# A change to a kernel

A Trainium2 kernel in Tile. Each change is traced through the code before it is run; then its result is given, and at the end why.

## The inputs

From the reference program:

~~~python
D_MODEL = 2048
BATCH = 1
SEQ = 1024
DEPTH = 1
GMLP_CHUNK = 128
GMLP_GROUPS = 4
GMLP_GROUP_DIM = 128
GMLP_WIDTH = GMLP_GROUPS * GMLP_GROUP_DIM
DN_HEADS = 8
DN_HEAD_DIM = 128
DN_WIDTH = DN_HEADS * DN_HEAD_DIM
DN_CONV = 4
DN_CHUNK = 64
XA_HEADS = 4
XA_HEAD_DIM = 128
XA_WIDTH = XA_HEADS * XA_HEAD_DIM
N_MEM = 256
MIX_WIDTH = GMLP_WIDTH + DN_WIDTH + XA_WIDTH
EPS = 1e-6
SEG_WIDTHS = (GMLP_WIDTH, GMLP_WIDTH, GMLP_WIDTH,
              DN_WIDTH, DN_WIDTH, DN_WIDTH, DN_WIDTH, DN_HEADS, DN_HEADS,
              XA_WIDTH, XA_WIDTH)
IN_WIDTH = sum(SEG_WIDTHS)
SPLIT_POINTS = tuple(sum(SEG_WIDTHS[:i + 1]) for i in range(len(SEG_WIDTHS) - 1))
kernel_name = "hybrid_gmlp_gated_deltanet_memxattn_block"
_drawn_inputs = setup_inputs
def setup_inputs(seed: int = 0) -> dict:
    key = jax.random.key(seed)
    ks = jax.random.split(key, 16)
    f32 = jnp.float32
    nrm = lambda k_, shp: jax.random.normal(k_, shp, f32)
    x = nrm(ks[0], (BATCH, SEQ, D_MODEL))
    mem = nrm(ks[1], (BATCH, N_MEM, D_MODEL))
    ln_g = 1.0 + 0.1 * nrm(ks[2], (DEPTH, D_MODEL))
    w_in = nrm(ks[3], (DEPTH, D_MODEL, IN_WIDTH)) * D_MODEL ** -0.5
    gmlp_ln_g = 1.0 + 0.1 * nrm(ks[4], (DEPTH, GMLP_WIDTH))
    gmlp_ln_b = 0.1 * nrm(ks[5], (DEPTH, GMLP_WIDTH))
    gmlp_ws = nrm(ks[6], (DEPTH, GMLP_GROUPS, GMLP_CHUNK, GMLP_CHUNK)) * GMLP_CHUNK ** -0.5
    gmlp_bs = 1.0 + 0.1 * nrm(ks[7], (DEPTH, GMLP_GROUPS, GMLP_CHUNK))
    conv_w = nrm(ks[8], (DEPTH, DN_CONV, 3 * DN_WIDTH)) * DN_CONV ** -0.5
    dn_a_log = jnp.log(jax.random.uniform(ks[9], (DEPTH, DN_HEADS), f32, minval=1.0, maxval=16.0))
    dt = jnp.exp(jax.random.uniform(ks[10], (DEPTH, DN_HEADS), f32,
                                    minval=math.log(1e-3), maxval=math.log(1e-1)))
    dn_dt_bias = dt + jnp.log(-jnp.expm1(-dt))
    dn_norm_g = 1.0 + 0.1 * nrm(ks[11], (DEPTH, DN_HEAD_DIM))
    mem_norm_g = 1.0 + 0.1 * nrm(ks[12], (DEPTH, D_MODEL))
    w_mem_kv = nrm(ks[13], (DEPTH, D_MODEL, 2 * XA_WIDTH)) * D_MODEL ** -0.5
    w_out = nrm(ks[14], (DEPTH, MIX_WIDTH, D_MODEL)) * MIX_WIDTH ** -0.5
    final_g = 1.0 + 0.1 * nrm(ks[15], (D_MODEL,))
    return {"x": x, "mem": mem, "ln_g": ln_g, "w_in": w_in,
            "gmlp_ln_g": gmlp_ln_g, "gmlp_ln_b": gmlp_ln_b, "gmlp_ws": gmlp_ws, "gmlp_bs": gmlp_bs,
            "conv_w": conv_w, "dn_a_log": dn_a_log, "dn_dt_bias": dn_dt_bias, "dn_norm_g": dn_norm_g,
            "mem_norm_g": mem_norm_g, "w_mem_kv": w_mem_kv, "w_out": w_out, "final_g": final_g}
def setup_inputs(seed=0):
    import zlib
    import numpy as np
    out = dict(_drawn_inputs(seed))
    spreads = {}
    factors = {'gmlp_ln_g': 4.471,
     'gmlp_ln_b': 4.129,
     'gmlp_bs': 3.209,
     'mem_norm_g': 8.0,
     'dn_norm_g': 3.029}
    for name, (base, spread) in spreads.items():
        noise = np.random.default_rng([zlib.crc32(name.encode()), seed]).standard_normal(out[name].shape)
        drawn = base * np.exp(spread * noise) if base else spread * noise
        out[name] = __import__('jax').numpy.asarray(drawn.astype(out[name].dtype))
    for name, factor in factors.items():
        out[name] = (out[name] * factor).astype(out[name].dtype)
    return out
~~~

## The kernel

This version passes the check below. Parts that the changes do not touch are left out, as marked.

~~~python
import heapq
import math
from contextlib import ExitStack, contextmanager
import concourse.bass as bass
import concourse.tile as tile
from concourse import mybir
from concourse._compat import with_exitstack
F32 = mybir.dt.float32
F32R = mybir.dt.float32r
AF = mybir.ActivationFunctionType
ALU = mybir.AluOpType
AX = mybir.AxisListType
PSUM = bass.MemoryType.PSUM
DRAM = bass.MemoryType.DRAM
P = 128
# ... lines 16 to 19 left out
HT = 512
NT = HT // P
NMEM = 256
GW, DW, XW = 512, 1024, 512
NG, NH, NX = 4, 8, 4
# ... lines 25 to 37 left out
class Op:
    __slots__ = ("eng", "fn", "args", "kw", "cls", "idx", "cost", "lat", "nbytes", "lock", "n", "succ", "ready", "at",
                 "tab", "lead", "tail")
class Engine:
    def __init__(self, plan, eng, ns):
        self.plan, self.eng, self.ns = plan, eng, ns
    def __getattr__(self, name):
        fn = getattr(self.ns, name)
# ... lines 46 to 56 stand in the diff
        self.seen = {}
        self.heir = {}
        self.users = {}
        self.cls = 5.0
        self.gate = None
        self.bundle = None
# ... lines 63 to 68 left out
    def rank(self, cls):
        old, self.cls = self.cls, cls
        yield
        self.cls = old
# ... lines 73 to 78 left out
    def together(self):
        self.bundle = []
        yield
        self.bundle = None
    def region(self, ap):
        name = ap.tensor.name
        step = list(ap.ap)
# ... lines 86 to 101 left out
        at = {0}
# ... lines 103 to 110 left out
    def add(self, eng, name, fn, args, kw):
        o = Op()
        o.eng, o.fn, o.args, o.kw, o.cls, o.idx = eng, fn, args, kw, self.cls, len(self.ops)
# ... lines 114 to 123 left out
        if self.gate is not None:
            deps.add(self.gate)
        for write, aps in ((False, ins), (True, outs)):
            for ap in aps:
# ... lines 128 to 130 left out
                for e in log:
                    q0, q1, m, w, op = e
                    if p0 < q1 and q0 < p1 and mask & m:
                        if (write or w) and op is not o:
# ... lines 135 to 145 left out
        if eng == "pe" and self.bundle is not None:
# ... lines 147 to 150 left out
        for d in deps:
            if d.lead is not o.lead and o.lead not in d.succ:
# ... lines 153 to 156 left out
    def price(self, o, name, outs, ins):
        out = outs[0]
        n = math.prod(out.shape[1:])
        both = [*outs, *ins]
        psum = any(i.space == PSUM for i in both)
        pointer = any(i.shape[-1] == 1 and math.prod(i.shape[1:]) == 1 for i in ins[1:])
        o.nbytes = o.lock = o.tab = 0
        o.lat = 0.0
        if name == "dma_start":
# ... lines 166 to 179 stand in the diff
            o.cost = (165.0 if psum else 200.0) + 0.82 * n + (105.0 if pointer else 0.0)
            o.cost += 100.0 if "accum_out" in o.kw else 0.0
        elif o.eng == "dve":
            n = max([n] + [math.prod(i.shape[1:]) for i in ins])
            o.cost = (n + 151) / 0.96 + (60.0 if pointer and name == "scalar_tensor_tensor" else 0.0)
            if name == "tensor_scalar" and not psum:
                o.cost = 150.0 + 0.65 * n
            o.lock = not psum and (name.startswith("tensor_") or name == "scalar_tensor_tensor")
            o.lock = o.lock and name != "tensor_reduce"
        else:
            o.lock = 1
            if name in ("memset", "affine_select"):
                o.cost = (100.0 if name == "memset" else 200.0) + 0.83 * n * (1 if name == "memset" else 1.4)
                o.lat = 800.0 if name == "affine_select" else 0.0
            else:
                o.cost = 750.0 + 200.0 * (n - 1) if n < 8 else 200.0 + 2.1 * n
    def run(self, ap):
        n = 1
        for s, k in reversed(list(ap.ap)[ap.space != DRAM :]):
            if k > 1 and s != n:
                break
            n *= k
        return n
    def issue(self):
# ... lines 204 to 208 left out
        for o in self.ops:
            if o.n == 0 and o.lead is o:
                heapq.heappush(soon[o.eng], (0.0, o.idx))
        left = len(self.ops)
        while left:
            best = None
            for e in free:
                if now[e]:
                    t = free[e]
                elif soon[e]:
# ... lines 219 to 221 left out
                if best is None or t < best[0]:
                    best = (t, e)
            t, e = best
            while soon[e] and soon[e][0][0] <= t:
                i = heapq.heappop(soon[e])[1]
                heapq.heappush(now[e], (self.ops[i].cls, i))
            head = self.ops[heapq.heappop(now[e])[1]]
            for o in (head, *head.tail):
# ... lines 230 to 234 left out
                end = t + o.cost
                if o.lock:
                    held[e] = end
                free[e] = end - min(self.OVERLAP[e], 0.5 * o.cost)
                done = end + o.lat
                if o.nbytes:
# ... lines 241 to 279 left out
):
# ... lines 281 to 284 left out
    ps = ctx.enter_context(tc.tile_pool(name="ps", bufs=1, space=PSUM))
    dr = ctx.enter_context(tc.tile_pool(name="dr", bufs=1, space=DRAM))
    R = Plan(nc)
    V, S, G, PE, Q = R.dve, R.act, R.pool, R.pe, R.sp
    rank, behind = R.rank, R.behind
    def C(shape, name, dt=F32):
        return sb.tile(list(shape), dt, name=name, tag=name)[:]
    def DT(shape, name, dt=F32):
        return dr.tile(list(shape), dt, name=name, tag=name)[:]
    class Ring:
        def __init__(self, tag, n, shape, pool=sb, dt=F32):
            self.bufs = [pool.tile(list(shape), dt, name=f"{tag}{i}", tag=f"{tag}{i}")[:] for i in range(n)]
# ... lines 297 to 315 left out
        R.users[t.tensor.name] = []
        R.heir[t.tensor.name] = old.tensor.name
# ... lines 318 to 328 left out
        R.users[t.tensor.name] = []
# ... lines 330 to 336 left out
    ring = {t: Slots(t, 2, [P, HT]) for t in ("kT", "qT", "vs", "kd", "ai")}
# ... lines 338 to 347 left out
    dnr = Ring("dn", 4, [P, HT], pool=ps)
# ... lines 349 to 359 left out
    G.affine_select(out=ident, in_=ident, compare_op=ALU.not_equal, fill=1.0, base=0,
                    pattern=[[-1, P]], channel_multiplier=1)
# ... lines 362 to 373 left out
    def mm(a, lhs, rhs, start, stop, cls=9):
        with rank(cls):
            return PE.matmul(a, lhs, rhs, start=start, stop=stop, skip_group_check=True)
    def triple(a, l, r, start, stop, cls=9):
# ... lines 378 to 394 left out
    states, steps, tblk = C([P, NH * P], "states"), C([P, HT], "steps"), C([P, 2 * NT, 64], "tblk")
    R.users[states.tensor.name] = []
# ... lines 397 to 405 left out
        for sl in parts or kv_parts(k):
            Q.dma_start(kvraw[k % 4][:, sl], w_mem_kv[k * P : (k + 1) * P, sl])
    def load_x(tt, tag, after=(None,) * 4):
# ... lines 409 to 412 left out
    y1 = C([P, 2 * NT, 32], "y1")
    rows = y1.rearrange("p c m -> p (c m)")[:, 0:P]
# ... lines 415 to 442 left out
    def spread_mem(q, parts=(range(4),)):
        h, l = (ring[t](F32R).rearrange("p (k n) -> p k n", k=4) for t in ("gt", "inv"))
        for ks in parts:
            for mt in range(2):
# ... lines 447 to 449 left out
                sl, k4 = slice(mt * P, (mt + 1) * P), slice(ks[0], ks[-1] + 1)
# ... lines 451 to 482 left out
    for k in range(KT):
# ... lines 484 to 494 left out
        for h in range(NX):
            sl = slice(h * P, (h + 1) * P)
            triple(ka[h][:, :NMEM], (hi[:, sl], lo[:, sl]), (mh[:, kk], ml[:, kk]), k == 0, k == KT - 1)
        for mt in range(2):
            sl = slice(mt * P, (mt + 1) * P)
# ... lines 500 to 517 left out
        if k == 7:
# ... lines 519 to 522 left out
            PE.matmul(pt[:, 0:NMEM], ones, dg, start=True, stop=True)
            S.copy(rmb, pt[:, 0:NMEM])
# ... lines 525 to 530 left out
    kv_d = DT([2, NX, P, 2, NMEM], "kvd")
    with rank(1):
        kfs = [t[:, i * NMEM : (i + 1) * NMEM] for t in (ring["xr"](), ring["xr"]()) for i in range(2)]
        for h in range(NX):
            S.copy(kfs[h], ka[h][:, :NMEM])
    for h in range(NX):
        V.tensor_tensor(out=kfs[h], in0=kfs[h], in1=rmb, op=ALU.mult)
    for mt in range(2):
        t = [ring["ai"](F32R) for _ in range(2)]
        S.activation(t[0], va[mt], AF.Copy, scale=rm[mt])
        V.scalar_tensor_tensor(t[1], va[mt], rm[mt], t[0], op0=ALU.mult, op1=ALU.subtract)
# ... lines 542 to 552 left out
    R.gate = kvmark[-1]
    G.affine_select(out=utri, in_=ones, compare_op=ALU.is_ge, fill=0.0, base=0,
                    pattern=[[1, P]], channel_multiplier=-1)
    Q.dma_start(rows[0:96], conv_w.rearrange("k (c p) -> (k c) p", p=P))
    Q.dma_start(rows[96:100], gmlp_ln_g[0].rearrange("(c p) -> c p", p=P))
    Q.dma_start(rows[100:104], gmlp_ln_b[0].rearrange("(c p) -> c p", p=P))
    Q.dma_start(rows[104:105], dn_norm_g)
# ... lines 560 to 565 left out
    pt = dnr()
    PE.transpose(pt[:, 0:105], rows[0:105], ident[0:105, 0:105])
    cw = C([P, 96], "cw")
    col2 = C([P, 9], "col2")
    S.copy(cw, pt[:, 0:96])
    S.copy(col2, pt[:, 96:105])
# ... lines 572 to 574 left out
    R.users[abw.tensor.name] = []
    abv = abw.rearrange("p (k c) -> p k c", c=32)
    G.memset(abv[:, :, 16:32], 0.0)
    V.tensor_copy(abv[:, :, 0:16], abf)
    st = [states[:, h * P : (h + 1) * P] for h in range(NH)]
    R.gate = None
    NJ = NH // 2
# ... lines 582 to 588 stand in the diff
    gv_d = [DT([P, NG, HT], f"gvd{h}") for h in range(2)]
    mix2_d = [[DT([2, P, HT], f"mixd{h}_{k}") for k in range(KT // 2)] for h in range(2)]
    mix_d = [[t[i] for t in ts for i in range(2)] for ts in mix2_d]
    set1 = list(range(NG, NG + NH))
    set2 = list(range(NG)) + list(range(NG + NH, KT))
    hs_d = [DT([NH, P, HT], f"hsd{i}") for i in range(4)]
    s2_d = [[DT([2, P, HT], f"sd{j}_{i}") for i in range(4)] for j in range(NH // 2)]
    s_d = [[t[k] for t in ts] for ts in s2_d for k in range(2)]
    def over(bufs):
        r = Ring("", 0, None)
        r.bufs = bufs
        return r
# ... lines 601 to 605 left out
    def prep1(i):
        tt = NT + i
# ... lines 608 to 610 left out
        for q in range(2):
            a, b, c, d, e = (pieces() for _ in range(5))
# ... lines 613 to 617 left out
            with R.together():
                for u, pair in enumerate(((c, a), (d, b))):
                    for kk in range(4):
                        for n, t in enumerate(pair):
                            g = 2 * n + kk % 2
                            PE.matmul(abp[g * 32 : g * 32 + 32, i * P : (i + 1) * P], abv[:, 4 * q + NH * u + kk],
# ... lines 624 to 632 left out
        with rank(1):
            S.activation(y, y, AF.Silu)
    abts = [C([P, NT, 2 * NH], f"abt{hf}") for hf in range(2)]
    y2 = C([P, 2 * NT, 64], "y2")
    G.memset(y2, 0.0)
    r3, ww = ([steps[:, i * P : (i + 1) * P] for i in two] for two in ((0, 1), (2, 3)))
# ... lines 639 to 645 stand in the diff
        NU = NT * NH
        sc = scs[hf]
        beta, gg, gc, egl, edk, ngb = (sc[:, i] for i in range(6))
        w0, w1, w2, w3, w4, egc = (sc[:, i] for i in range(6, 12))
        abt = abts[hf]
        with rank(1):
            S.activation(beta, abt[:, :, NH:], AF.Tanh, scale=0.5)
            V.tensor_scalar(beta, beta, 1.0, 0.5, op0=ALU.add, op1=ALU.mult)
            V.tensor_tensor(out=w0, in0=abt[:, :, 0:NH], in1=rep(dtb, NT), op=ALU.add)
# ... lines 655 to 666 left out
            V.tensor_tensor(out=gg, in0=w0, in1=rep(nal, NT), op=ALU.mult)
            dp = dnab()
            ggf = gg.rearrange("p t h -> p (t h)")
            PE.matmul(dp[:, 0:NU], utri, ggf, start=True, stop=True)
            PE.matmul(dp[:, NU : 2 * NU], ones, ggf, start=True, stop=True)
            gcf = gc.rearrange("p t h -> p (t h)")
# ... lines 673 to 677 left out
            S.activation(egc, gc, AF.Exp)
            V.tensor_scalar(ngb, egc, -1.0, None, op0=ALU.mult)
            V.tensor_scalar(w0, gc, -1.0, None, op0=ALU.mult)
            tp = dnab()
            PE.transpose(tp[0:NU, 0:P], gcf, ident)
# ... lines 683 to 685 left out
            PE.transpose(tp[0:NU, 0:P], egc.rearrange("p t h -> p (t h)"), ident)
            V.tensor_copy(gr, tp[0:NU, 0:P])
            Q.dma_start(ecs[hf].rearrange("t h p -> (t h) p"), gr)
        for h in range(NH):
            e = tok(ring["E"]())
            Q.dma_start(e, gcs[hf][:, h].partition_broadcast(P))
            G.affine_select(out=e, in_=e, compare_op=ALU.is_ge, fill=NEG, base=0,
                            pattern=[[0, NT], [1, P]], channel_multiplier=-1)
            for tt in range(NT):
# ... lines 695 to 697 left out
    def to_tokens(*pairs):
        with R.together():
            for src, tp in pairs:
                for tt in range(NT):
                    PE.transpose(tp[:, tt * P : (tt + 1) * P], src[:, tt * P : (tt + 1) * P], ident)
        return [tok(tp) for src, tp in pairs]
    def conv(which, h, hf, o):
# ... lines 705 to 707 left out
        if hf == 0:
            G.memset(xr[:, 0:3], 0.0)
# ... lines 710 to 716 left out
    def by_token(o, src, scale):
        for tt in range(NT):
            S.activation(o[:, tt], src[:, tt], AF.Copy, scale=scale[:, tt : tt + 1])
    def sumsq(o, src):
        for tt in range(NT):
            S.activation(jk[:, 0:P], src[:, tt], AF.Square, accum_out=o[:, tt : tt + 1])
    def qk(h, hf, tiles, hs, gt, bank):
# ... lines 724 to 731 left out
        V.tensor_tensor(out=hs[:, 3], in0=hs[:, 2], in1=edk[:, :, h], op=ALU.mult)
# ... lines 733 to 741 left out
        V.tensor_tensor(out=hs[:, 4], in0=hs[:, 4], in1=hs[:, 1], op=ALU.mult)
        ch, cl = (ring["inv"](F32R).rearrange("p (t s c) -> p t s c", s=2, c=P) for _ in range(2))
        for i, src in enumerate((k, q)):
            split_to(ch[:, :, i], cl[:, :, i], tok(src), V)
        for t2 in range(NT // 2):
            d = bank
            for j in range(2):
                tt = 2 * t2 + j
                triple(d[:, j * 2 * P : (j + 1) * 2 * P], (ch[:, tt, 0], cl[:, tt, 0]), (ch[:, tt], cl[:, tt]),
                       True, True, R.cls)
            dv = d.rearrange("p (t s c) -> p t s c", s=2, c=P)
            ts = slice(2 * t2, 2 * t2 + 2)
            V.tensor_tensor(out=gt[:, ts], in0=dv[:, :, 0], in1=e[:, ts], op=ALU.mult)
            V.tensor_tensor(out=ai[:, ts], in0=dv[:, :, 1], in1=e[:, ts], op=ALU.mult)
        V.tensor_tensor(out=q, in0=q, in1=vs.rearrange("p t c -> p (t c)"), op=ALU.mult)
    def blocks_out(gt, n):
        gv = gt.rearrange("p h t i -> p (h t) i")
        gdr = [DT([8, 32, 32], f"gdr{n}_{b}") for b in range(4)]
        for b in range(4):
            sl = slice(b * 32, (b + 1) * 32)
            with rank(1):
                Q.dma_start(gdr[b].rearrange("c j i -> j c i"), gv[sl, :, sl])
# ... lines 764 to 778 stand in the diff
                            pattern=[[1, 32], [-1, 32]], channel_multiplier=0)
        with rank(cls):
            for j in range(31):
                n1, m = 31 - j, j + 1
                tv = tmp[:, 0 : n1 * m].rearrange("p (n m) -> p n m", m=m)
# ... lines 784 to 859 stand in the diff
        heads = []
        for i, h in enumerate(hp):
            kd, ai, vs = (t[:, tt] for t in rest[i])
            at = 2 * i if scan_banks[0] is scan_banks[1] else 0
            d = [scan_banks[i][:, (at + k) * P : (at + k + 1) * P] for k in range(2)]
            heads.append((st[h], qs[i][:, sl], ks[i][:, sl], kd, ai, vs, ut[:, i, tt], *d, r3[i], ww[i],
                          egl[:, tt, h : h + 1], ngb[:, tt, h : h + 1]))
        first, last = hf == tt == 0, (hf, tt) == (1, NT - 1)
        with rank(1):
            if not first:
                with R.together():
                    for s, q, k, kd, ai, vs, u, d0, d1, r, w, e, n in heads:
                        PE.matmul(d0, k, s, start=True, stop=True)
                for s, q, k, kd, ai, vs, u, d0, d1, r, w, e, n in heads:
                    V.scalar_tensor_tensor(r, d0, n, vs, op0=ALU.mult, op1=ALU.add)
            with R.together():
                for s, q, k, kd, ai, vs, u, d0, d1, r, w, e, n in heads:
                    PE.matmul(d1, u, vs if first else r, start=True, stop=True)
            for s, q, k, kd, ai, vs, u, d0, d1, r, w, e, n in heads:
                S.activation(w, d1, AF.Copy, scale=-1.0)
            with R.together():
                if not last:
                    for s, q, k, kd, ai, vs, u, d0, d1, r, w, e, n in heads:
                        PE.matmul(d1, kd, w, start=True, stop=True)
                for s, q, k, kd, ai, vs, u, d0, d1, r, w, e, n in heads:
                    if not first:
                        PE.matmul(d0, q, s, start=True, stop=False)
                    PE.matmul(d0, ai, w, start=first, stop=True)
            for s, q, k, kd, ai, vs, u, d0, d1, r, w, e, n in heads:
                if first:
                    V.tensor_copy(s, d1)
                elif not last:
                    V.scalar_tensor_tensor(s, s, e, d1, op0=ALU.mult, op1=ALU.add)
            for s, q, k, kd, ai, vs, u, d0, d1, r, w, e, n in heads:
                S.copy(vs, d0)
    def heads_out(hf, hp, hss, rest):
        obs = [vs for kd, ai, vs in rest]
        for hs, ob in zip(hss, obs):
# ... lines 898 to 901 left out
        for h, ob, bank in zip(hp, obs, scan_banks):
            (tp,) = to_tokens((ob.rearrange("p t c -> p (t c)"), bank))
            if h < NJ:
                S.activation(ob, tp, AF.Copy, scale=col2[:, 8:9])
                Q.dma_start(tok(o_d[hf][h]), ob)
            else:
                e, y = sums(), ob.rearrange("p t c -> p (t c)")
                Q.dma_start(e, g_d[hf][h - NJ])
                V.scalar_tensor_tensor(ob, tp, col2[:, 8:9], tok(e), op0=ALU.mult, op1=ALU.mult)
                head_done(h, hf, y)
    def front(p, hf, banks):
        hp = (2 * p, 2 * p + 1)
        gt = ring["gt"]().rearrange("p (h t i) -> p h t i", h=2, i=P)
        for i, h in enumerate(hp):
            tiles, hs = front_sets(), ring["hs"]()
            conv(1, h, hf, tiles[1])
            conv(0, h, hf, tiles[0])
            qk(h, hf, tiles, hs, gt[:, i], banks[i])
            V.tensor_copy(late_hs[:, hf, h], hs[:, 0:5:4])
# ... lines 921 to 932 stand in the diff
            V.tensor_copy(hss[-1][:, 0:5:4], late_hs[:, hf, h])
            for d, t in zip(late_d[hf][h], tiles):
                Q.dma_start(t, d)
# ... lines 936 to 950 stand in the diff
    late_hs = C([P, 2, NH, 2, NT], "lhs")
    def halves(t):
        n = t.shape[1] // 2
        return [t[:, i * n : (i + 1) * n] for i in range(2)]
    def quarters(t):
# ... lines 956 to 958 left out
    pieces = over(ring["tn"].bufs + [ring["kT"]() for _ in range(2)] + x1)
    with rank(4):
        for i in range(NT):
# ... lines 962 to 964 left out
    with rank(1):
        S.copy(ab, abp)
        for tt in range(NT):
            PE.transpose(tp[:, tt * P : (tt + 1) * P], ab[:, tt * P : (tt + 1) * P], ident)
        for hf, abt in enumerate(abts):
            lo, hi = (tok(tp)[:, :, i * 32 : i * 32 + 2 * NH] for i in (2 * hf, 2 * hf + 1))
            S.copy(abt, lo)
            V.tensor_tensor(out=abt, in0=abt, in1=hi, op=ALU.add)
    decays(0)
    early = [t for t in [ring["gt"](), ring["gt"](), ring["inv"]()] for t in halves(t)]
    lefts_lo = over([*halves(own(alq[2], "ll", "alo2", 4 * HT)), own(ah3[0], "lm", "ahi30", 2 * HT)])
    lefts_hi = over(halves(own(ahq[2], "lh", "ahi2", 4 * HT)))
    obs = quarters(heir(alq[3], "obs", "alo3"))
    ob = over(obs)
# ... lines 979 to 981 left out
    raw, rlo, rhi = map(over, (raws, rlos, rhis))
    wide6 = acc + dnr.bufs[2:4]
    def load2(ts, src):
        if len(ts) == 1:
            n = ts[0].shape[1] // 2
            Q.dma_start(ts[0].rearrange("p (k n) -> p k n", n=n), src)
        else:
            for t, x_ in zip(ts, src):
                Q.dma_start(t, x_)
        return ts
    def split_in(lo, hi, src=None):
        with rank(2):
            split_to(hi, lo, lo.bitcast(F32) if src is None else src, V)
        return hi, lo
    def add(o, a, b, cls=1):
        with rank(cls):
# ... lines 998 to 1000 left out
    def seven(left, right, banks, takes, order, rows=False, last=False, first=0):
        for n, key in enumerate(order):
            c, m = divmod(key, 10)
            bank = banks(key)
            def product(t, i, a, ws, part=None):
                for u in range(2):
                    l, (hi, lo) = a[u], ws
                    o = bank[t]
                    if rows:
                        l = [x_[:, t * P : (t + 1) * P] for x_ in l]
# ... lines 1011 to 1049 left out
    def loaded(src, tiles=None):
# ... lines 1051 to 1069 left out
    def m_left(m, js, tiles=None):
# ... lines 1071 to 1134 left out
    def rights_of(columns):
        return rights_made([
            (lo, width, lambda i, b, j, k=1, at=at, width=width: blk(w_in, NH * i + j, at[b], k, width))
            for lo, (width, at) in zip((0, 2 * HT), columns)
        ])
    def ahead(columns, dst):
        def take(t, a):
            o = hand_over()
            with rank(1):
                S.copy(o, a)
            with rank(3):
                Q.dma_start(dst[t], o)
        seven(held_left, [rights_of(columns)], lambda m: wide6, {2: take}, (2,))
    def project_stage(columns, done, dest=None, left=h_left, first_yu=None, then=None, made=None, **how):
# ... lines 1149 to 1151 left out
        if made:
            for y, src in zip(yus, made):
                with rank(4):
                    Q.dma_start(y, src)
        def keep(o, a):
            with rank(1):
                S.copy(o, a)
        def fin(hf, b, t, a, y=None):
            o = dest(hf, t) if dest and b == 1 else ob()
            if y is None:
# ... lines 1162 to 1175 left out
        rights, at = [rights_of(columns)], 0
# ... lines 1177 to 1182 left out
    def to_heads(h0):
        def done(hf, b, t, y):
            which, h = (b, h0 + t) if t < NJ else (2, h0 + 2 * b + t - NJ)
            Q.dma_start(p_d[which][h][:, hf * HT : (hf + 1) * HT], y)
        return done
    def heads_of(h0):
        c, half = h0 * P, HT // 2
        return (HT, (C_Q + c, C_K + c)), (half, (C_DV + c, C_DV + c + half))
    hand_over = over([ring["ai"]() for k in range(2)] + halves(ring["inv"]()))
    zv = ((HT, (C_DZ + HT, C_DZ)), (HT // 2, (C_V, C_V + HT // 2)))
    NA = 1
    def others():
        for cs, d in zip((heads_of(NJ), zv)[:NA], yu_d):
# ... lines 1196 to 1202 stand in the diff
    vs01 = halves(heir(ah3[1], "sm", "ahi31", 2 * HT))
    os = heir(alq[1], "os", "alo1")
    own_set = quarters(os)
    back_sets = [[ring[tag]() for tag in ("qT", "kT", "kd", "ai", "vs")] for k in range(2)]
    front_sets = over([own_set, *back_sets])
    sums = over(vs01)
# ... lines 1209 to 1227 stand in the diff
        for t, x_ in zip(ts, (mix_d[0][set1[j]], mix_d[1][set1[j]], mix_d[1][set2[j]])):
            Q.dma_start(t, x_)
        V.tensor_tensor(out=d, in0=c, in1=d, op=ALU.add)
        Q.dma_start(s_d[j][0], d)
        V.tensor_tensor(out=c, in0=a, in1=c, op=ALU.subtract)
        Q.dma_start(s_d[j][2], c)
        V.tensor_tensor(out=a, in0=d, in1=a, op=ALU.subtract)
        Q.dma_start(s_d[j][1], a)
        Q.dma_start(c, mix_d[0][set2[j]])
        V.tensor_tensor(out=c, in0=c, in1=a, op=ALU.subtract)
        Q.dma_start(s_d[j][3], c)
    def head_done(h, hf, y):
        Q.dma_start(mix_d[hf][NG + h], y)
        if hf == 1 and h >= NJ:
# ... lines 1242 to 1246 left out
    def mix_done(j, hf, y):
        Q.dma_start(mix_d[hf][set2[j]], y)
        if hf == 1 and j >= NJ:
            with rank(2.4):
                a, b, c = (sums() for _ in range(3))
                for t, x_ in zip((a, b, c), (s_d[j][2], mix_d[1][set1[j]], mix_d[0][set2[j]])):
                    Q.dma_start(t, x_)
# ... lines 1254 to 1263 left out
        V.tensor_tensor(out=y, in0=y, in1=e, op=ALU.mult)
# ... lines 1265 to 1268 left out
    def spatial(hf):
        vts = over(vs01)
        for tt in range(NT):
            x_ = vts()
            Q.dma_start(tok(x_), gv_d[hf][:, :, tt * P : (tt + 1) * P])
            bank = dnr.bufs[1]
            for g in range(NG):
                PE.transpose(bank[:, g * P : (g + 1) * P], tok(x_)[:, g], ident)
# ... lines 1277 to 1284 left out
            for g in range(NG):
                Q.dma_start(v_d[hf][g][:, tt], v[:, g * P : (g + 1) * P])
    def gated(hf, b, t, y):
        if t < NJ:
            (gate_late, gate)[b](hf, t, y)
# ... lines 1290 to 1296 stand in the diff
    wt = tok(ring["E"]())
    Q.dma_start(wt, gmlp_ws[0].rearrange("g t s -> t g s"))
    tp = dnr.bufs[1]
    for g in range(NG):
        PE.transpose(tp[:, g * P : (g + 1) * P], wt[:, g], ident)
    for g in range(NG):
        V.tensor_tensor(out=wsT[g], in0=tp[:, g * P : (g + 1) * P], in1=utri, op=ALU.mult)
    tp = dnr.bufs[1]
    for g in range(NG):
        sl = slice(g * P, (g + 1) * P)
        PE.matmul(tp[:, sl], ones, wsT[g], start=True, stop=True)
# ... lines 1308 to 1321 stand in the diff
            Q.dma_start(x_d[c][hf][t], y)
            return
        e = el()
        Q.dma_start(e, x_d[c][hf][t])
        V.tensor_tensor(out=y, in0=y, in1=e, op=ALU.mult)
        mix_done(j, hf, y)
    seen = set()
    def gmlp(hf, g, y):
# ... lines 1330 to 1332 left out
        for tt in range(NT):
            PE.matmul(hand[:, tt * P : (tt + 1) * P], vg[:, tt], wsT[g], start=True, stop=True)
        with rank(1):
            V.scalar_tensor_tensor(vg, tok(hand), col2[:, g : g + 1], rep(bt[g], NT), op0=ALU.mult, op1=ALU.add)
        S.activation(y, y, AF.Gelu_apprx_tanh)
        V.tensor_tensor(out=y, in0=y, in1=t, op=ALU.mult)
# ... lines 1339 to 1342 left out
    def blocks(c0, c1, *dones, dest=None):
        project_stage(((HT, (c0, c1)),), lambda hf, b, t, y: dones[b](hf, t, y), dest)
    blocks(C_U, C_Z, gmlp, gmlp_gate)
    sm = 1.0 / math.sqrt(P)
    mkT, mv = [], []
    for n, (tag, to) in enumerate((("gt", mkT), ("inv", mv))):
        for i in range(NX // 2):
            t = ring[tag](F32R).rearrange("p (h s m) -> p h s m", h=2, s=2)
            G.dma_start(t, kv_d[n, 2 * i : 2 * i + 2].rearrange("h p s m -> p h s m"))
            to += [t[:, 0], t[:, 1]]
    xab = [heir(b, f"xa{i}", f"ut{i}", 2 * HT, F32R) for i, b in enumerate(ring["ut"].bufs)]
    xat = [t[:, i * HT : (i + 1) * HT] for t in xab for i in range(2)]
    xat += [heir(b, f"xb{i}", f"xr{i}", HT + 3, F32R)[:, 0:HT] for i, b in enumerate(ring["xr"].bufs)]
    cqs = [[ring[tag]() for tag in tags for k in range(2)] for tags in (("kT", "qT"), ("vs", "kd"))]
    sums = over([t.rearrange("p c m -> p (c m)") for t in (y2, tblk)] + ring["tn"].bufs)
    def attend(hf, h, y):
        cq, pT = xat[0:2], (xat[2:4], xat[4:6])
        with rank(1.5):
            split_to(*cq, y, V)
            for t2 in range(2):
                d = dnr()
                for j in range(2):
                    tt = 2 * t2 + j
                    sl = slice(tt * P, (tt + 1) * P)
                    dj = d[:, j * NMEM : (j + 1) * NMEM]
                    PE.matmul(dj, cq[0][:, sl], mkT[h][:, 0], start=True, stop=False)
                    PE.matmul(dj, cq[0][:, sl], mkT[h][:, 1], start=False, stop=False)
                    PE.matmul(dj, cq[1][:, sl], mkT[h][:, 0], start=False, stop=True)
# ... lines 1371 to 1386 left out
                for m in range(2):
                    sl = slice(t2 * 2 * P, (t2 + 1) * 2 * P)
                    split_to(pT[m][0][:, sl], pT[m][1][:, sl], tp[:, 2 * m * P : (2 * m + 2) * P], V)
            d = dnr()
            for m in range(2):
                sl = slice(m * P, (m + 1) * P)
# ... lines 1393 to 1401 left out
    blocks(C_CZ, C_CQ, attn_gate, attend, dest=lambda hf, t: cqs[hf][t])
# ... lines 1403 to 1406 left out
    def close(half_, t):
        r, r0 = ssy[half_][t], half_ * HT + t * P
        V.scalar_tensor_tensor(r[:, 4:5], r[:, 3:4], 1.0 / D, r[:, 4:5], op0=ALU.mult, op1=ALU.add)
        rsqrt_to(r[:, 5:6], r[:, 4:5])
        for c in (3, 0, 1, 2):
            y = ys[half_][t][c]
            to = Q
# ... lines 1414 to 1417 left out
            else:
                S.activation(y, y, AF.Copy, scale=r[:, 5:6])
                if half_ == 0 and t >= 2:
                    to = S
            to.dma_start(out[r0 : r0 + P, c * HT : (c + 1) * HT], y)
    def square(half_, t, c):
        S.activation(jk, ys[half_][t][c], AF.Square, accum_out=ssy[half_][t][:, c : c + 1])
# ... lines 1425 to 1435 left out
    for cp, tiles in enumerate(out_set):
        for (hf, b), ts in tiles.items():
# ... lines 1438 to 1440 left out
        (hf, b), r0 = key, key[0] * HT + t * P
# ... lines 1442 to 1452 left out
        def more(m, key, after=None):
# ... lines 1454 to 1461 left out
        def final(m, key, c, after=None):
# ... lines 1463 to 1511 left out
    for i, (shape, dtype) in enumerate(_OUTS):
# ... lines 1513 to 1519 left out
~~~

## The check

Each version is built for the chip and then run in the instruction-level simulator with its race detector on. The run must end, and the outputs must be finite and agree with the reference within bounds. A version can fail by a data race, a semaphore race, a deadlock, NaN or inf, wrong values, a read of memory that it has not written, or a refusal by the build. The simulator fills memory that was never written with NaN and refuses most reads of bytes that still belong to an earlier tile. Tile gives a tile its slot at its first write; tiles of one tag take their slots in the order in which the code first writes them, while other ready work may be reordered; a deadlock over slots is found when the kernel is built.

## Change 1, to the kernel above

~~~diff
--- before.py
+++ after.py
@@ -46,11 +46,11 @@
         return lambda *a, **k: self.plan.add(self.eng, name, fn, a, k)
 class Plan:
     SEEN = {"pe": 55.0, "act": 35.0, "dve": 35.0, "pool": 78.0, "sp": 60.0}
-    SLACK = 300.0
+    SLACK = 200.0
     OVERLAP = {"pe": 0.0, "act": 90.0, "dve": 80.0, "pool": 50.0, "sp": 0.0}
     DMA_RATE = 350.0
-    DMA_FIXED = 3500.0
-    SWITCH = 250.0
+    DMA_FIXED = 4200.0
+    SWITCH = 400.0
     TABLE, HOLD = 1300.0, 6000.0
     def __init__(self, nc):
         self.ops = []
@@ -166,14 +166,14 @@
             o.cost = {"sp": 490.0, "act": 100.0, "pool": 800.0}[o.eng]
             rows = math.prod(out.shape[:-1])
             src = ins[0]
-            o.nbytes = max(4 * math.prod(out.shape), 512 * rows)
-            if min(self.run(out), self.run(src)) < HT:
-                o.nbytes *= 1.28
+            o.nbytes = max(4 * math.prod(out.shape), 256 * rows)
             if out.space != DRAM and list(src.ap)[0][0] == 0:
-                o.lat = 1500.0
+                o.nbytes *= 3.0
+            elif P <= min(self.run(out), self.run(src)) < HT:
+                o.nbytes *= 1.1
         elif o.eng == "pe":
             passes = 1 if ins[0].dtype == F32R else 2 if name == "transpose" else 4
-            o.cost = max(13.3 + n / 2.4 * passes, 222.0 if passes == 4 else 110.0) if out.shape[0] == P else 30.0
+            o.cost = max(13.3 + n / 2.4 * passes, 222.0 if passes == 4 else 110.0) if out.shape[0] == P else 55.0 if n == P else 24.0
             o.lat = 175.0
         elif o.eng == "act":
             o.tab = FITS.get(o.args[2], 0) if name == "activation" else 0
@@ -582,7 +582,7 @@
     p_d = [[DT([P, SEQ], f"pd{w}_{h}") for h in range(NH)] for w in range(3)]
     g_d = [[DT([P, HT], f"gd{hf}_{h}") for h in range(NJ)] for hf in range(2)]
     late_d = [[[DT([P, HT], f"late{hf}_{h}_{i}") for i in range(4)] for h in range(NH)] for hf in range(2)]
-    gt_d = [[DT([P, 2 * HT], f"gtd{hf}_{p}") for p in range(NJ)] for hf in range(2)]
+    gg_d = [DT([P, 2 * NT * NJ, P], f"ggd{i}") for i in range(2)]
     o_d = [[DT([P, HT], f"od{h}_{i}") for i in range(NJ)] for h in range(2)]
     x_d = [[[DT([P, HT], f"xd{c}{h}_{i}") for i in range(NJ)] for h in range(2)] for c in range(2)]
     v_d = [[DT([P, NT, P], f"vd{h}_{g}") for g in range(NG)] for h in range(2)]
@@ -639,7 +639,7 @@
     scs = [C([P, 12, NT, NH], f"sc{hf}") for hf in range(2)]
     gcs, ecs = ([DT([NT, NH, P], f"{n}{hf}") for hf in range(2)] for n in ("gcd", "ecd"))
     e_d = [[DT([P, NT, P], f"ed{hf}_{h}") for h in range(NH)] for hf in range(2)]
-    scan_banks, work = dnr.bufs[0:2], over(dnr.bufs[0:2])
+    scan_banks = dnr.bufs[0:2]
     dnab = over(scan_banks)
     abp, turn_bank = scan_banks[0], over(scan_banks[1:2])
     def decays(hf):
@@ -764,15 +764,13 @@
         return gdr
     def flat(start, *aps):
         start(*(a.rearrange("p a b -> p (a b)") for a in aps))
-    def inverse(gdrs, n, cls):
-        nr = 32 * len(gdrs)
-        gd = ring["inv"]()[0:nr].rearrange("p (a b) -> p a b", b=32)
+    def inverse(gdrs, gg, n, cls):
+        gd, ti = (ring["inv"]().rearrange("p (a b) -> p a b", b=32) for _ in range(2))
         for i, gdr in enumerate(gdrs):
             for b in range(4):
                 with rank(1):
-                    flat(Q.dma_start, gd[i * 32 + b * 8 : i * 32 + (b + 1) * 8], gdr[b])
-        ti = ring["inv"]()[0:nr].rearrange("p (a b) -> p a b", b=32)
-        tmp = itmp[0:nr]
+                    flat(Q.dma_start, gd[b * 32 + i * 8 : b * 32 + (i + 1) * 8], gdr[b])
+        tmp = itmp
         with rank(4):
             G.memset(ti, 0.0)
             G.affine_select(out=ti, in_=ti, compare_op=ALU.not_equal, fill=1.0, base=0,
@@ -784,76 +782,97 @@
                 V.tensor_tensor(out=tv, in0=bc(gd[:, j, j + 1 :], m), in1=rep(ti[:, j, 0:m], n1), op=ALU.mult)
                 V.tensor_tensor(out=ti[:, j + 1 :, 0:m], in0=ti[:, j + 1 :, 0:m], in1=tv, op=ALU.add)
             V.tensor_copy(gd.rearrange("p i m -> p m i"), ti)
-        tdr, udr = ([DT([32, 32, 32], f"{t}{n}_{i}") for i in range(len(gdrs))] for t in ("tdr", "udr"))
-        for i in range(len(gdrs)):
-            with rank(1):
-                flat(Q.dma_start, tdr[i], ti[i * 32 : (i + 1) * 32])
-                flat(Q.dma_start, udr[i], gd[i * 32 : (i + 1) * 32])
-        return list(zip(tdr, udr))
-    def levels(gt, tdr, udr):
-        NB = 2 * NT
-        def twos(a):
-            v = a.rearrange("p (q e) m -> p q e m", e=2)
-            return v[:, :, 0], v[:, :, 1]
-        g = gt.rearrange("p h t i -> p (h t) i")
-        ut = ring["ut"]().rearrange("p (h t i) -> p h t i", h=2, i=P)
-        t, u = tblk, ut.rearrange("p h t i -> p (h t) i")
-        (ge, go), (te, to), (ue, uo) = twos(g), twos(t), twos(u)
-        def blocks_in(dst, src, b, e=slice(0, NB)):
-            Q.dma_start(dst, src[b * NB : (b + 1) * NB][e].rearrange("c i j -> i c j"))
-        even, odd = slice(0, NB, 2), slice(1, NB, 2)
-        G.memset(ue[32:64, :, 64:96], 0.0)
+        tdr, udr = (DT([P, 32, 32], f"{t}{n}") for t in ("tdr", "udr"))
         with rank(1):
-            Q.dma_start(ge[64:P, :, 0:64], go[0:64, :, 64:P])
-            blocks_in(t[0:32, :, 0:32], tdr, 0)
-            blocks_in(to[64:96, :, 0:32], tdr, 2, even)
-            blocks_in(to[64:96, :, 32:64], tdr, 2, odd)
+            flat(Q.dma_start, tdr, ti)
+            flat(Q.dma_start, udr, gd)
+        return levels(gg, tdr, udr, n)
+    def levels(gg, tdr, udr, n):
+        d0, d1 = dnr.bufs[0:2]
+        u10, u23 = (DT([32, 32, 32], f"{t}{n}") for t in ("ulo", "uhi"))
+        u64 = DT([32, 64, 64], f"u64{n}")
+        ga, ub = (ring["inv"]() for _ in range(2))
+        gc, tc_, uc, yc = (t.rearrange("p (k m) -> p k m", m=32) for x_ in (ga, ub) for t in halves(x_))
+        tlo, uhi = (ring["gt"]().rearrange("p (k m) -> p k m", m=64) for _ in range(2))
+        ux, dt, du = (t.rearrange("p (k m) -> p k m", m=32) for t in (tblk.rearrange("p c m -> p (c m)"), d0, d1))
+        g64, y = (t.rearrange("p (k m) -> p k m", m=64) for t in (ga, ub))
+        dy = [d.rearrange("p (x m) -> p x m", m=64) for d in (d0, d1)]
+        low = lambda q: slice(32 * q, 32 * q + 32)
+        half = lambda q: slice(64 * q, 64 * q + 64)
+        def turn_in(dst, src):
+            Q.dma_start(dst, src.rearrange("k i j -> i k j"))
+        def every(d, w):
+            return d.rearrange("(x w) i j -> w x i j", w=2)[w]
+        with rank(1):
+            G.memset(tlo, 0.0)
+            G.memset(uhi, 0.0)
+            for b in range(2):
+                for h in range(2):
+                    sl, r0 = low(2 * b + h), 64 * b + 16 * h
+                    Q.dma_start(gc[sl], gg[low(2 * b), 16 * h : 16 * h + 16, low(2 * b + 1)])
+                    turn_in(tc_[sl], tdr[r0 : r0 + 16])
+                    turn_in(uc[sl], udr[r0 + 32 : r0 + 48])
+            for i in range(2):
+                for q in range(2):
+                    r0 = 32 * q + 16 * i
+                    turn_in(tlo[low(2 * i + q), :, low(q)], tdr[r0 : r0 + 16])
+                    turn_in(uhi[low(2 * i + q), :, low(q)], every(udr[64 + 32 * q : 96 + 32 * q], i))
+            with R.together():
+                for k in range(16):
+                    for r in range(4):
+                        PE.matmul(du[low(r), k], gc[low(r), k], tc_[low(r), k], start=True, stop=True)
+            S.copy(yc, du)
+            for h in range(2):
+                Q.dma_start(g64[half(h)], gg[half(0), 16 * h : 16 * h + 16, half(1)])
+            with R.together():
+                for turned_ in (0, None, 1):
+                    for k in range(0, 16, 2):
+                        for b in (1, 0):
+                            for h in range(2):
+                                r = low(2 * b + h)
+                                if turned_ is not None:
+                                    w = h ^ turned_
+                                    PE.matmul(du[low(2 * w + 1 - b), 8 * h + k // 2], yc[r, k + w], uc[r, k + w],
+                                              start=True, stop=True)
+                                elif b == 0:
+                                    for c in (k, k + 1):
+                                        PE.matmul(dt[low(2 * h + 1), c], uc[r, c], yc[r, c], start=True, stop=True)
+            for i in range(2):
+                S.copy(tlo[low(2 * i + 1), :, low(0)], dt[low(2 * i + 1)])
+                V.tensor_copy(uhi[low(2 * i), :, low(1)], du[low(2 * i)])
+                S.copy(ux[low(2 * i + 1)], du[low(2 * i + 1)])
+            for w in range(2):
+                for d, t in ((u10, ux[low(2 * w + 1)]), (u23, uhi[low(2 * w), :, low(1)])):
+                    Q.dma_start(every(d, w).rearrange("x i j -> i x j"), t)
+            sides = [(x_, h, w) for x_ in range(8) for h in range(2) for w in range(2)]
+            with R.together():
+                for x_, h, w in sides:
+                    k = 2 * x_ + w
+                    PE.matmul(dy[h][half(w), x_], g64[half(h), k], tlo[half(h), k], start=True, stop=True)
+            S.copy(y[:, 0:8], dy[0])
+            V.tensor_copy(y[:, 8:16], dy[1])
+            with R.together():
+                for x_, h, w in sides:
+                    x2 = 8 * h + x_
+                    PE.matmul(dy[w][half(h), x_], y[half(w), x2], uhi[half(w), x2], start=True, stop=True)
+            f = tlo.rearrange("p (x w) m -> p w x m", w=2)
+            S.copy(f[:, 0], dy[0])
+            V.tensor_copy(f[:, 1], dy[1])
+            for h in range(2):
+                Q.dma_start(u64[16 * h : 16 * h + 16].rearrange("k i j -> i k j"), tlo[half(h)])
+        return udr, u10, u23, u64
+    def load_u(blocks, e):
+        udr, u10, u23, u64 = blocks
+        ut = ring["ut"]()
+        u = ut.rearrange("p (c i) -> p c i", i=P)
+        cs = slice(8 * e, 8 * e + 8)
+        with rank(1):
             for b in range(4):
                 sl = slice(b * 32, (b + 1) * 32)
-                blocks_in(u[sl, :, sl], udr, b)
-            blocks_in(te[32:64, :, 32:64], tdr, 1, even)
-            blocks_in(te[64:96, :, 0:32], tdr, 0, odd)
-            blocks_in(te[96:P, :, 32:64], tdr, 1, odd)
-            blocks_in(ue[0:32, :, 64:96], udr, 2, odd)
-            blocks_in(ue[32:64, :, 96:P], udr, 3, odd)
-        d = work()
-        d32 = d[:, 0 : NB * 32].rearrange("p (c m) -> p c m", m=32)
-        with R.together():
-            for c in range(NB):
-                for b in (0, 64):
-                    tc = to[64:96, c // 2, c % 2 * 32 : c % 2 * 32 + 32] if b else t[0:32, c, 0:32]
-                    PE.matmul(d32[b + 32 : b + 64, c], g[b : b + 32, c, b + 32 : b + 64], tc, start=True, stop=True)
-        for b in (0, 64):
-            S.copy(y1[b + 32 : b + 64], d32[b + 32 : b + 64])
-        G.memset(ge[0:64, :, 0:64], 0.0)
-        G.memset(ge[64:P, :, 64:P], 0.0)
-        du = work()
-        d32 = du[:, 0 : NB * 32].rearrange("p (c m) -> p c m", m=32)
-        de, do = twos(d32)
-        with R.together():
-            for c in range(NB):
-                for b in (0, 64):
-                    PE.matmul(d32[b : b + 32, c], y1[b + 32 : b + 64, c], u[b + 32 : b + 64, c, b + 32 : b + 64],
-                              start=True, stop=True)
-                b = c % 2 * 64 + 32
-                PE.matmul(d32[b : b + 32, c], u[32:64, c, 32:64], y1[32:64, c], start=True, stop=True)
-        S.copy(te[32:64, :, 0:32], de[32:64])
-        S.copy(te[96:P, :, 0:32], do[96:P])
-        S.copy(ue[0:32, :, 96:P], do[64:96])
-        for b in (64, 0):
-            S.copy(u[b : b + 32, :, b + 32 : b + 64], d32[b : b + 32])
-        z = y2.rearrange("p (q e) m -> p q (e m)", e=2)
-        d = work()[:, 0 : NB * 32].rearrange("p (q m) -> p q m", m=64)
-        for q in range(NB // 2):
-            PE.matmul(d[:, q], ge[:, q], te[:, q], start=True, stop=True)
-        S.copy(z[64:P, :, 0:64], d[64:P])
-        S.copy(z[0:64, :, 64:P], d[0:64])
-        d = work()[:, 0 : NB * 32].rearrange("p (q m) -> p q m", m=64)
-        for q in range(NB // 2):
-            PE.matmul(d[:, q], z[:, q], ue[:, q, 64:P], start=True, stop=True)
-        S.copy(ue[0:64, :, 64:P], d[0:64])
-        S.copy(uo[0:64, :, 64:P], d[64:P])
-        return ut
+                Q.dma_start(u[sl, :, sl], udr[b * 32 + 8 * e : b * 32 + 8 * e + 8].rearrange("c i j -> i c j"))
+            for d, r0, n in ((u10, 0, 32), (u23, 64, 32), (u64, 0, 64)):
+                Q.dma_start(u[r0 : r0 + n, :, r0 + n : r0 + 2 * n], d[cs].rearrange("c i j -> i c j"))
+        return ut.rearrange("p (h t i) -> p h t i", h=2, i=P)
     def scan_step(hf, hp, tt, qs, ks, rest, ut):
         egl, ngb = scs[hf][:, 3], scs[hf][:, 5]
         sl = slice(tt * P, (tt + 1) * P)
@@ -921,12 +940,11 @@
             for d, t in zip(late_d[hf][h], tiles[:4]):
                 Q.dma_start(d, t)
         gdr = blocks_out(gt, f"{hf}{p}")
-        Q.dma_start(gt_d[hf][p].rearrange("p (h t i) -> p h t i", h=2, i=P), gt)
+        e = 8 * (2 * hf + p % 2)
+        Q.dma_start(gg_d[p // 2][:, e : e + 8], gt.rearrange("p h t i -> p (h t) i"))
         return gdr
-    def front_late(p, hf, inv):
+    def front_late(p, hf):
         hp = (2 * p, 2 * p + 1)
-        gt = ring["gt"]()
-        Q.dma_start(gt, gt_d[hf][p])
         qs, ks, hss, rest = [], [], [], []
         for h, tiles in zip(hp, back_sets):
             hss.append(ring["hs"]())
@@ -936,15 +954,14 @@
             qs.append(tiles[0])
             ks.append(tiles[1])
             rest.append([tok(t) for t in tiles[2:]])
-        return hf, hp, gt.rearrange("p (h t i) -> p h t i", h=2, i=P), qs, ks, hss, rest, inv
-    def values(hf, hp, gt, qs, ks, hss, rest, inv):
+        return hf, hp, qs, ks, hss, rest
+    def values(hf, hp, qs, ks, hss, rest):
         for i, h in enumerate(hp):
             v = ring["tn"]()
             conv(2, h, hf, v)
             bank = scan_banks[i]
             by_token(rest[i][2], to_tokens((v, bank))[0], hss[i][:, 4])
-    def back(hf, hp, gt, qs, ks, hss, rest, inv, ut=None):
-        ut = ut or levels(gt, *inv)
+    def back(hf, hp, qs, ks, hss, rest, ut):
         for tt in range(NT):
             scan_step(hf, hp, tt, qs, ks, rest, ut)
         heads_out(hf, hp, hss, rest)
@@ -1196,7 +1213,7 @@
             ahead(cs, d)
     project_stage(heads_of(0), to_heads(0), left=held_left, first_yu=early, first=2, then=others)
     decays(1)
-    for u in (*ring["ut"].bufs, tblk):
+    for u in ring["ut"].bufs:
         G.memset(u, 0.0)
     abh = heir(abw, "sq", "abw", KT * 32)
     itmp = abh[:, 0 : HT // 2]
@@ -1209,19 +1226,19 @@
     with rank(2.6):
         gdrs = [front(p, hf, scan_banks) for hf in range(2) for p in range(2)]
     project_stage(heads_of(NJ), to_heads(NJ), made=yu_d[0] if NA > 0 else None)
-    inv = inverse(gdrs, "a", 1.9)
+    inv = inverse(gdrs, gg_d[0], "a", 1.9)
     front_sets = over([own_set])
-    scan_banks, work = [dnr.bufs[0]] * 2, over(dnr.bufs[0:1])
+    scan_banks = [dnr.bufs[0]] * 2
     gdrs = []
     def back_of(p, hf, inv):
-        state = front_late(p, hf, inv)
-        ut = levels(state[2], *state[-1])
+        state = front_late(p, hf)
+        ut = load_u(inv, 2 * hf + p % 2)
         values(*state)
         back(*state, ut)
     with rank(2.6):
         for hf in range(2):
             for n in range(2):
-                back_of(n, hf, inv[hf * 2 + n])
+                back_of(n, hf, inv)
                 gdrs.append(front(2 + n, hf, [dnr.bufs[1]] * 2))
     def all_sums(j, ts):
         a, c, d = ts
@@ -1290,7 +1307,7 @@
         else:
             Q.dma_start(gv_d[hf][:, 2 * b + t - NJ], y)
     project_stage(zv, gated, made=yu_d[1] if NA > 1 else None)
-    inv = inverse(gdrs, "b", 1.9)
+    inv = inverse(gdrs, gg_d[1], "b", 1.9)
     wsT, bt = ([t[:, 2 * HT + g * P : 2 * HT + (g + 1) * P] for g in range(NG)] for t in raws)
     bsb = ring["E"]()
     Q.dma_start(bsb, gmlp_bs[0].rearrange("g t -> (g t)").partition_broadcast(P))
@@ -1308,14 +1325,14 @@
         V.scalar_tensor_tensor(bt[g], tp[:, sl], col2[:, 4 + g : 5 + g], bsb[:, sl], op0=ALU.mult, op1=ALU.add)
     for hf in range(2):
         spatial(hf)
-    scan_banks, work = dnr.bufs[0:2], over(dnr.bufs[2:3])
+    scan_banks = dnr.bufs[0:2]
     hand = dnr.bufs[3]
     wide = acc
     el = over([abh[:, 0:HT], ring["tn"].bufs.pop()])
     with rank(2.6):
         for hf in range(2):
             for n in range(2):
-                back_of(2 + n, hf, inv[hf * 2 + n])
+                back_of(2 + n, hf, inv)
     def both(c, j, hf, t, y):
         if (c, hf, t) not in seen:
             seen.add((c, hf, t))
~~~

### Trace

1. Hunks in order.
- `Plan` constants and `price`: issue order only.
- `gt_d` becomes `gg_d`, two DRAM tiles [128, 32, 128].
- `work` is dropped in three places.
- `inverse`: the row of `gd` becomes `b*32 + i*8`. `tdr` and `udr` are single [128,32,32] tiles, and it calls the new `levels`.
- `levels` is rewritten for 32 matrices. It uses two `inv` tiles, two `gt` tiles, `tblk`, banks `dnr.bufs[0:2]`, and DRAM `u10`, `u23`, `u64`.
- `load_u` is new and fills a `ut` tile.
- `front` stores into `gg_d`; `front_late`, `values` and `back` lose `gt` and `inv`.
- The memset of `tblk` is removed.
- The callers pass `gg_d[0]` and `gg_d[1]`.

2. Index K of a matrix. `gdrs` is ordered hf outer, p inner, so i = 2hf + p%2. Row of `tdr`/`udr` = 32b + 8i + c = 32b + K, with K = 8i + c. `front` writes `gg_d[p // 2][:, e : e + 8]` with e = 8(2hf + p%2): 0, 8, 16, 24, the same K. `load_u(inv, 2 * hf + p % 2)` slices `8*e`. The three agree. `gg_d[0]` is declared with 2·4·4 = 32 entries, and `gc` reads 0:32, all written by the four fronts.

3. Loads of level 1. Partition group r = 2b + h holds K = 16h + k.
- `gc` takes G[block 2b, K, block 2b+1].
- `tc_` takes `tdr[64b + 16h ...]`, which is T of block 2b.
- `uc` takes `udr[r0 + 32 ...]`, which is U of block 2b+1. The last trip ends at 80 + 48 = 128, in bounds.

`halves` gives 512 columns = 16×32 if an `inv` tile has 1024 columns, which `gd` as [32,32] per partition confirms. `tlo` as [16,64] fits `gt` (2·4·128 = 1024). `tblk` is 8×64 = 512 = 16×32.

4. First matmul group:
`PE.matmul(du[low(r), k], gc[low(r), k], tc_[low(r), k], start=True, stop=True)`.
Operands at partitions 32r give row tile r, and the output at 32r gives column tile r. All four write bank `d1`, but each in its own quadrant. The Trainium skill, "PSUM — Partial Sum Buffer", measures the error for two row tiles in one bank × quadrant, while quoting AWS that different row tiles may not access one bank at once. The removed passing code wrote `d32[b+32:b+64]` from rows 0 and 64 into one bank, each into its own quadrant, so disjoint quadrants were accepted there. All 16×32 columns on all 128 partitions are written before `S.copy(yc, du)`.

5. Does the second group put two row tiles into one quadrant? The output is `du[low(2w + 1 - b), 8h + k//2]` and the operands sit at row tile r = 2b + h. For `turned_ = 0`, w = h:
- b=1, h=0: row 2 → quadrant 0.
- b=1, h=1: row 3 → quadrant 2.
- b=0, h=0: row 0 → quadrant 1.
- b=0, h=1: row 1 → quadrant 3.

Within the pass each quadrant has one row tile. For `turned_ = 1`, w = 1−h:
- row 2 → quadrant 2
- row 3 → quadrant 0
- row 0 → quadrant 3
- row 1 → quadrant 1

So quadrant 0 of `d1` gets row tile 2 (columns k' 0..7) in pass 0 and row tile 3 (k' 8..15) in pass 1. The same holds for every quadrant of `d1`.

6. What separates the two passes? Only the `None` pass: 32 matmuls into `dt` (bank `d0`), rows 0 and 1 to quadrants 1 and 3. That is queue order. The three passes sit in one `R.together()` bundle and write disjoint columns, so no data dependency joins them. No other engine reads `du` between them, since the copies come after the bundle. Two TensorE instructions in Tile get queue order only, which does not cover different row tiles. "TensorE: Matmul & The Clock Gate" states that matmuls start and end in program order, so 32 intervening matmuls make overlap on silicon unlikely. Nothing, however, makes pass 1 wait for pass 0 to complete. No printed line synchronises the pair.

7. Did the removed code contain such a pair unguarded? In the old `du` group, quadrant 0 took row 32, quadrant 1 row 32, quadrant 2 row 96 and quadrant 3 row 32, so one row tile per quadrant. The pattern of step 5 is new. Group 1 versus pass 0 (row 0 then row 2 into quadrant 0) is closed by `S.copy(yc, du)`, because pass 0 reads `yc`.

8. Values of pass 0/1. The product is Y^T·U = U_{2b} G U_{2b+1} for K = 16h + k + w, stored at index 8h + k/2 = K//2 with parity w. `every(d, w)` maps x to 2x + w, which matches. Case b=1 lands in `low(2w)` and is copied to `uhi[low(2i), :, low(1)]` and on to `u23`. Case b=0 lands in `low(2w+1)`, then `ux`, then `u10`. `uhi` is loaded with `every(udr[64+32q ...], i)`, the same parity layout. `ux` partitions 32:64 and 96:128 are written before their only reads, so the lost `tblk` memset does no harm here. Each matmul has `start=True` and nothing accumulates, so the written-bits do not matter.

9. `dt[low(2h+1), c]` = T1·Y for K = 16h + c, copied to `tlo[low(2i+1), :, low(0)]`. `tlo` is indexed K = 16i + k and its upper-right block comes from the memset. `S.copy(ux, du)` and `V.tensor_copy(uhi, du)` touch different quadrants, and Tile serialises same-bank pairs of two engines.

10. The 64-wide groups. `dy[h][half(w), x_]` takes row tile h into bank h. `dy[w][half(h), x_]` takes row tile w into bank w. Each bank has one row tile per group, and each group depends on copies out of the earlier one. `g64` overwrites `ga` after group 1 has read it, and `y` overwrites `ub` after group 2; both are same-tile write-after-read. `y[half(w), 8h+x]` is K = 16h + 2x + w, with `uhi` index K//2. `f[:, w]` puts the result at k = 2x + w, so `u64[16h + k]` is right.

11. `load_u` writes the diagonal blocks, (0,1), (2,3) and [0:64, 64:128]. The lower blocks keep the zeros of `G.memset(u, 0.0)`, provided `ring["ut"]()` returns the same buffers. The ring definitions and `Slots` are left out. The same gap hides whether the four `inv` requests can deadlock. On the printed lines `gd` and `ti` are released once stored to `tdr` and `udr`, before `ga` and `ub` need data.

12. Weighing. Indices, coverage and shapes agree throughout. The one open fault is step 5: passes 0 and 1 write every quadrant of bank `dnr.bufs[1]` from two different row tiles with only queue order and the `None` pass between them. This pair occurs on every schedule, at the first `inverse`. It is expected to be reported as a PSUM bank conflict. A pass remains possible if the distance of 32 matmuls counts as order. Slot or builder problems in omitted lines rank lower.

Verdict before the run: it fails with a data race (chance of passing: 42 in 100).

### Result

The version failed with a data race.

~~~text
PsumBankConflict: PSUM bank conflict (core 0): PE WRITE(dn1_112) and the earlier PE WRITE(dn1_112) both use PSUM bank 5, partitions 64-95, and nothing orders them: the earlier instruction is PE instruction #3063 and engine PE is only synchronized with PE instructions through #3030. PSUM collision: two Tensor Engine matmuls from different row tiles (stationary operands at SBUF partitions 96 and 64, tiling mode 32x32) write the same PSUM bank quadrant (partitions 64-95 and 64-95) without ordering. The PE array runs different row tiles of one tiling mode concurrently; on trn2 this is NRT error 1004 (PSUM_COLLISION) at 4 or more fp32 columns per matmul and silently wrong sums at 1-2 columns.
Prior Instruction I-5440 :  PE Matmult out=[dt.float32@dn1_112_set+33248:[[512, 32], [1, 32]]] in=[dt.float32@inv_25_433_set+98784:[[1024, 32], [1, 32]], dt.float32@inv_25_433_set+99296:[[1024, 32], [1, 32]]] start_tensor_calc=True stop_tensor_calc=True tile_size=(32, 32) tile_position=(96, 64) 
Current Instruction I-5477 :  PE Matmult out=[dt.float32@dn1_112_set+32768:[[512, 32], [1, 32]]] in=[dt.float32@inv_25_433_set+65568:[[1024, 32], [1, 32]], dt.float32@inv_25_433_set+66080:[[1024, 32], [1, 32]]] start_tensor_calc=True stop_tensor_calc=True tile_size=(32, 32) tile_position=(64, 64) 
~~~

## Trying a fix

Steps 5 and 6 found this: in bank 5, `dn1_112`, partitions 64-95, the earlier write I-5440 (#3063, row 96) is pass 0 and I-5477 (row 64) is pass 1. A wait for pass 0 is needed; copying out before reusing its columns supplies it without another bank.

~~~diff
--- before.py
+++ after.py
@@ -825,21 +825,23 @@
             for h in range(2):
                 Q.dma_start(g64[half(h)], gg[half(0), 16 * h : 16 * h + 16, half(1)])
-            with R.together():
-                for turned_ in (0, None, 1):
+            for turned_ in range(2):
+                with R.together():
                     for k in range(0, 16, 2):
                         for b in (1, 0):
                             for h in range(2):
-                                r = low(2 * b + h)
-                                if turned_ is not None:
-                                    w = h ^ turned_
-                                    PE.matmul(du[low(2 * w + 1 - b), 8 * h + k // 2], yc[r, k + w], uc[r, k + w],
-                                              start=True, stop=True)
-                                elif b == 0:
-                                    for c in (k, k + 1):
-                                        PE.matmul(dt[low(2 * h + 1), c], uc[r, c], yc[r, c], start=True, stop=True)
+                                r, w = low(2 * b + h), h ^ turned_
+                                PE.matmul(du[low(2 * w + 1 - b), k // 2], yc[r, k + w], uc[r, k + w],
+                                          start=True, stop=True)
+                    if turned_ == 0:
+                        for c in range(16):
+                            for h in range(2):
+                                PE.matmul(dt[low(2 * h + 1), c], uc[low(h), c], yc[low(h), c], start=True, stop=True)
+                for i in range(2):
+                    x0 = 8 * (i ^ turned_)
+                    xs = slice(x0, x0 + 8)
+                    V.tensor_copy(uhi[low(2 * i), xs, low(1)], du[low(2 * i), 0:8])
+                    S.copy(ux[low(2 * i + 1), xs], du[low(2 * i + 1), 0:8])
             for i in range(2):
                 S.copy(tlo[low(2 * i + 1), :, low(0)], dt[low(2 * i + 1)])
-                V.tensor_copy(uhi[low(2 * i), :, low(1)], du[low(2 * i)])
-                S.copy(ux[low(2 * i + 1)], du[low(2 * i + 1)])
             for w in range(2):
                 for d, t in ((u10, ux[low(2 * w + 1)]), (u23, uhi[low(2 * w), :, low(1)])):
~~~

Both passes now write columns 0:8 of each quadrant of `du`. Pass 1 must wait for the copies that read those columns, and they wait for pass 0, so the two row tiles are ordered in every quadrant. The destination slice `8 * (i ^ turned_)` keeps the old index 8h + k//2. No storage is added. The main risk is a later fault in `load_u` or the scan that the conflict hid. Chance of passing: 77 in 100.

The patched version passed the check.

The pass confirms that the reported pair is ordered and that the regrouped columns give values within bounds; the patched version was not run on a chip. Both row tiles still write each quadrant of `du`, but `V.tensor_copy` and `S.copy` of columns 0:8 now stand between the passes, so the patch cures the fault. It gives up the single bundle and lets pass 1 start only after those copies.

## Why change 1 failed

The deciding rule is in the message and in the Trainium skill's "PSUM — Partial Sum Buffer": TensorE writes from different row tiles of one tiling mode into one bank × quadrant need synchronization by software. Before the change, the old `du` group gave each quadrant one row tile, and the copies into `y1`, which it reads, stood between that group and the one before it.

Harm on a chip is unclear (not run): that page measures collisions for such pairs, while the page cited in step 6 has matmuls ending in program order, which makes overlap across 34 matmuls unlikely.

The trace in hindsight. Steps 5 and 6 decided it and hold. Step 5's tables already contain the reported pair, although its worked example used quadrant 0.

The failing run settles step 12's doubt: distance in the PE queue does not count as order for the checker. It also settles step 11's doubt about a slot deadlock, since the build produced a program. Step 11 rested on the left-out ring and `Slots` lines. Step 4 leaned on the old code for disjoint quadrants; the patched version keeps the first group's four row tiles in one bank on separate quadrants and passes. The trace named no second fault, and none showed. The failing run compared no values; the patched version's pass bears out steps 8 to 11, with the columns of `du` regrouped.

To carry over. When a change packs row-tiled matmuls into PSUM, tabulate for each bank × quadrant the operand start partitions that write it between two synchronizing points. Where one quadrant of a bank gets two row tiles of one tiling mode between two such points, give one of them another bank or quadrant, or put a wait for the earlier one (here through the copies) or an explicit drain between them; queue distance does not order them.
